# A change to a kernel

A Trainium2 kernel in raw Bass. Each change is traced through the code before it is run; then its result is given, and at the end why.

## The inputs

From the reference program:

~~~python
D_MODEL = 1024
BATCH = 1
SEQ = 2048
DEPTH = 1
N_META = 16
CONV_WIDTH = 512
CONV_K = 31
N_HEADS = 8
HEAD_DIM = 64
ATTN_WIDTH = N_HEADS * HEAD_DIM
Q_BLOCK = 128
N_GROUPS = 8
EXPERTS_PER_GROUP = 8
N_EXPERTS = N_GROUPS * EXPERTS_PER_GROUP
TOP_K = 2
D_EXPERT = 256
ROW_BLOCK = 256
RMS_EPS = 1e-6
LN_EPS = 1e-5
IN_SPLITS = (2 * CONV_WIDTH, ATTN_WIDTH, ATTN_WIDTH, ATTN_WIDTH, N_HEADS, D_MODEL, D_MODEL)
IN_COLS = sum(IN_SPLITS)
kernel_name = "hybrid_conformer_fox_hmoe_block"
_drawn_inputs = setup_inputs
def setup_inputs(seed: int = 0) -> dict:
    key = jax.random.key(seed)
    ks = jax.random.split(key, 24)
    f32 = jnp.float32
    nrm = lambda k, shape, scale: jax.random.normal(k, shape, f32) * scale
    return {
        "x": nrm(ks[0], (BATCH, SEQ, D_MODEL), 1.0),
        "meta": nrm(ks[1], (N_META, D_MODEL), 1.0),
        "norm1_g": 1.0 + nrm(ks[2], (DEPTH, D_MODEL), 0.02),
        "w_in": nrm(ks[3], (DEPTH, D_MODEL, IN_COLS), D_MODEL ** -0.5),
        "b_in": nrm(ks[4], (DEPTH, IN_COLS), 0.02),
        "dw_w": nrm(ks[5], (DEPTH, CONV_K, CONV_WIDTH), CONV_K ** -0.5),
        "dw_b": nrm(ks[6], (DEPTH, CONV_WIDTH), 0.02),
        "conv_ln_g": 1.0 + nrm(ks[7], (DEPTH, CONV_WIDTH), 0.02),
        "conv_ln_b": nrm(ks[8], (DEPTH, CONV_WIDTH), 0.02),
        "w_conv_out": nrm(ks[9], (DEPTH, CONV_WIDTH, D_MODEL), CONV_WIDTH ** -0.5),
        "b_conv_out": nrm(ks[10], (DEPTH, D_MODEL), 0.02),
        "q_norm_g": 1.0 + nrm(ks[11], (DEPTH, HEAD_DIM), 0.02),
        "k_norm_g": 1.0 + nrm(ks[12], (DEPTH, HEAD_DIM), 0.02),
        "b_forget": jax.random.uniform(ks[13], (DEPTH, N_HEADS), f32, 1.0, 3.0),
        "w_attn_out": nrm(ks[14], (DEPTH, ATTN_WIDTH, D_MODEL), ATTN_WIDTH ** -0.5),
        "w_out": nrm(ks[15], (DEPTH, D_MODEL, D_MODEL), D_MODEL ** -0.5),
        "norm2_g": 1.0 + nrm(ks[16], (DEPTH, D_MODEL), 0.02),
        "w_group": nrm(ks[17], (DEPTH, D_MODEL, N_GROUPS), D_MODEL ** -0.5),
        "b_group": nrm(ks[18], (DEPTH, N_GROUPS), 0.01),
        "w_router": nrm(ks[19], (DEPTH, D_MODEL, N_EXPERTS), D_MODEL ** -0.5),
        "b_router": nrm(ks[20], (DEPTH, N_EXPERTS), 0.01),
        "w_gate": nrm(ks[21], (DEPTH, N_EXPERTS, D_MODEL, D_EXPERT), D_MODEL ** -0.5),
        "w_up": nrm(ks[22], (DEPTH, N_EXPERTS, D_MODEL, D_EXPERT), D_MODEL ** -0.5),
        "w_down": nrm(ks[23], (DEPTH, N_EXPERTS, D_EXPERT, D_MODEL), D_EXPERT ** -0.5),
    }
def setup_inputs(seed=0):
    import zlib
    import numpy as np
    out = dict(_drawn_inputs(seed))
    spreads = {}
    factors = {'norm1_g': 3.673,
     'b_in': 2.807,
     'conv_ln_g': 3.786,
     'conv_ln_b': 4.315,
     'b_conv_out': 3.013,
     'q_norm_g': 6.257,
     'k_norm_g': 5.761,
     'norm2_g': 2.751,
     'b_group': 4.077,
     'b_router': 6.298}
    for name, (base, spread) in spreads.items():
        noise = np.random.default_rng([zlib.crc32(name.encode()), seed]).standard_normal(out[name].shape)
        drawn = base * np.exp(spread * noise) if base else spread * noise
        out[name] = __import__('jax').numpy.asarray(drawn.astype(out[name].dtype))
    for name, factor in factors.items():
        out[name] = (out[name] * factor).astype(out[name].dtype)
    return out
~~~

## The kernel

This version passes the check below. Parts that the changes do not touch are left out, as marked.

~~~python
from contextlib import ExitStack
import concourse.bass as bass
import concourse.mybir as mybir
from concourse.alu_op_type import AluOpType as ALU
F32 = mybir.dt.float32
F32R = mybir.dt.float32r
BF16 = mybir.dt.bfloat16
I32 = mybir.dt.int32
U32 = mybir.dt.uint32
ACT = mybir.ActivationFunctionType
AX = mybir.AxisListType
P = 128
# ... lines 13 to 26 left out
EXPERTS = GROUPS * PER_GROUP
DE = 256
# ... lines 29 to 42 left out
def register_waits(sem):
    passed = {}
    def wait(eng, semaphore, value):
        eng.wait_ge(semaphore, value)
        if not isinstance(value, int):
            key = str(eng.engine).split(".")[-1]
            if key not in passed:
                passed[key] = sem(f"waits_passed_{key}")
            eng.sem_inc(passed[key], 1)
    return wait
def raw(ap):
    return ap.bitcast(F32)
def pair_matmuls(pe, out, lhs, rhs, first, last):
    pe.matmul(out, lhs[0], rhs[0], start=first, stop=False)
    pe.matmul(out, lhs[0], rhs[1], start=False, stop=False)
    return pe.matmul(out, lhs[1], rhs[0], start=False, stop=last)
class FirstHead:
# ... lines 60 to 79 left out
    def load(self, sp, it, h, keys, q_hi, q_lo, decay):
        rows = slice(h * HD, (h + 1) * HD)
        for half in range(2):
            part = slice(half * HD, (half + 1) * HD)
            sp.dma_start(raw(keys[part, :]), self.qk_d[it + PAIRS, half, rows, :]).then_inc(self.loaded[h], 16)
        sp.dma_start(decay[:, :], self.decay_d[bass.ds(it * 2 + h, 1), :].to_broadcast([P, L]))\
          .then_inc(self.loaded[h], 16)
        for half in range(2):
            part = slice(half * HD, (half + 1) * HD)
            sp.dma_start(raw(q_hi[part, :]), self.qk_d[it, 0, rows, META:L]).then_inc(self.loaded[h], 16)
            sp.dma_start(raw(q_lo[part, :]), self.qk_d[it, 1, rows, META:L]).then_inc(self.loaded[h], 16)
def stage_project(nc, x, meta, norm1_g, w_in, b_in, dw_w, dw_b, q_norm_g, k_norm_g, b_forget,
                  conv_d, gate_d, qk_d, v_d, decay_d, first_head):
    with ExitStack() as ctx:
        def sb(name, shape, dt=F32):
            return ctx.enter_context(nc.sbuf_tensor("project_" + name, shape, dt))
        def sem(name):
            return nc.alloc_semaphore("project_" + name)
        wait = register_waits(sem)
# ... lines 99 to 118 left out
        bank = ctx.enter_context(nc.psum_tensor("project_bank", [P, 8, 512], F32))
# ... lines 120 to 265 left out
        def _(pool):
# ... lines 267 to 303 left out
            def split_w(n, b, loads, width=P):
# ... lines 305 to 308 left out
                nc.gpsimd.tensor_tensor(w_lo[:, b, :, 0:width], w_raw[:, b, :, 0:width],
                                        raw(w_hi[:, b, :, 0:width]), ALU.subtract).then_inc(w_split, 1)
# ... lines 311 to 325 left out
        def _(pe):
# ... lines 327 to 345 left out
            def project_rows(b, chunks, i, rows, width=P):
                at, size = chunks[i]
                for c in rows:
                    m = pair_matmuls(nc.tensor, bank[0:width, i, 0:size],
# ... lines 350 to 389 left out
            def pair_tile(it, b):
# ... lines 391 to 397 left out
                first = isinstance(it, int) and it == 0 and b == 0
                project(it * 2 + (N_FRONT + b), b, CHUNKS, (it * 2 + (N_FRONT + b), it * 2 + (2 * CT + b)),
                        between=lambda i: None if first and i == 0 else head_sum(5 * b + i - 1))
                if isinstance(it, int) and it * 2 + b == N_QK - 1:
# ... lines 402 to 420 left out
        def _(act):
# ... lines 422 to 436 left out
            def tokens_hi(p):
                act.wait_ge(xn_turned, p + 1)
                nc.scalar.activation(xnT_hi[:, :, token_cols(p)], turned_bank(p), ACT.Copy).then_inc(xn_hi_ready, 1)
# ... lines 440 to 483 left out
            def pair_tile(it, b):
# ... lines 485 to 490 left out
                def high_of(g):
                    at, size = CHUNKS[g % 5]
                    wait(act, qn_ready, it * 10 + (g + 1))
                    nc.scalar.activation(work[:, 1 + 2 * (g // 5 % 2), at:at + size].bitcast(F32R),
                                         work[:, 0, at:at + size], ACT.Copy).then_inc(q_hi_ready, 1)
                first = isinstance(it, int) and it * 2 + b == 0
                last = isinstance(it, int) and it * 2 + b == N_QK - 1
# ... lines 498 to 519 left out
            for it in range(0, N_V // 2):
                for b in range(2):
# ... lines 522 to 528 left out
                    for g in range(5):
# ... lines 530 to 532 left out
                        nc.scalar.activation(
                            value_half(b, 4 * g, tiles, 0).bitcast(F32R),
                            bank[:, 5 + r, 0:tiles * P].rearrange("p (t h e) -> p t h e", h=2, e=HD),
                            ACT.Copy).then_inc(v_hi_ready, 1)
# ... lines 537 to 552 left out
        def _(dve):
# ... lines 554 to 578 left out
            def tokens_lo(p):
                dve.wait_ge(xn_hi_ready, p + 1)
                nc.vector.tensor_tensor(xnT_lo[:, :, token_cols(p)], turned_bank(p), raw(xnT_hi[:, :, token_cols(p)]),
                                        ALU.subtract).then_inc(xn_lo_ready, 1)
# ... lines 583 to 643 left out
            def pair_tile(it, b):
                def low_of(g):
# ... lines 646 to 648 left out
                    nc.vector.tensor_tensor(work[:, slot + 1, at:at + size].bitcast(F32R),
                                            work[:, 0, at:at + size], work[:, slot, at:at + size],
                                            ALU.subtract).then_inc(q_lo_ready, 1)
                dve.wait_ge(qk_stored[b], it * 32 + 16)
                for i, (at, size) in enumerate(CHUNKS):
# ... lines 654 to 660 left out
                    if i >= 1 or not (isinstance(it, int) and it * 2 + b == 0):
                        low_of(g - 1)
                if isinstance(it, int) and it * 2 + b == N_QK - 1:
# ... lines 664 to 672 left out
            for it in range(0, N_V // 2):
                for b in range(2):
                    for g in range(5):
# ... lines 676 to 678 left out
                        nc.vector.tensor_tensor(
                            value_half(b, 4 * g, tiles, 1).bitcast(F32R),
                            bank[:, 5 + r, 0:tiles * P].rearrange("p (t h e) -> p t h e", h=2, e=HD),
                            value_half(b, 4 * g, tiles, 0), ALU.subtract).then_inc(v_lo_ready, 1)
# ... lines 683 to 694 left out
            nc.vector.scalar_tensor_tensor(out=work[0:HEADS, 0, 0:L], in0=work[0:HEADS, 0, 0:L], scalar=0.0,
                                           in1=work[0:HEADS, 1, 0:L], op0=ALU.min, op1=ALU.subtract)\
# ... lines 697 to 699 left out
            nc.vector.tensor_tensor_scan(work[0:HEADS, 1, 0:L], work[0:HEADS, 2, 0:L], work[0:HEADS, 0, 0:L],
                                         0.0, ALU.mult, ALU.subtract).then_inc(f_vec, 1)
W_CHUNKS = 2 * CT
class MergeStart:
    PAIR_BUFS = 4
    def __init__(self, ctx, nc, first_head, conv_ln_g, conv_ln_b, w_conv_out, b_conv_out, w_attn_out, conv_d, gate_d):
        def sb(name, shape, dt=F32):
            return ctx.enter_context(nc.sbuf_tensor("merge_" + name, shape, dt, side="right"))
        def sem(name):
            return ctx.enter_context(nc.semaphore("merge_" + name))
# ... lines 710 to 756 left out
def stage_attend(nc, first_head, merge, v_d, o_d, inv_d):
    with ExitStack() as ctx:
        def sb(name, shape, dt=F32):
            return ctx.enter_context(nc.sbuf_tensor("attend_" + name, shape, dt))
        def sem(name):
            return ctx.enter_context(nc.semaphore("attend_" + name))
        wait = register_waits(sem)
# ... lines 764 to 798 left out
        turned = sem("turned")
# ... lines 800 to 812 left out
        def before(it, j):
# ... lines 814 to 827 left out
        def _(sp):
# ... lines 829 to 831 left out
            def load_values(it, h):
                wait(sp, o_read, it * 16 + (8 * h + 8))
                sp.dma_start(raw(values[:, h, :, :]),
# ... lines 835 to 879 left out
        def _(pe):
            pe.sem_inc(turned, 1)
            pe.sem_inc(pv_done, 1)
            def score(it, u, g):
# ... lines 884 to 886 left out
                pe.wait_ge(s_read, before(it, j))
# ... lines 888 to 896 left out
            def turn(it, u, g):
# ... lines 898 to 902 left out
                pe.wait_ge(lo_done, before(it, j))
# ... lines 904 to 906 left out
                m.then_inc(turned, 1)
# ... lines 908 to 956 left out
        def _(act):
            act.sem_inc(exp_done, 2)
            act.sem_inc(o_read, 16)
            def exponentials(it, u):
                last = N_GROUP[u] - 1
                act.wait_ge(s_read, it * PAIR_GROUPS + (FIRST[u + 1] + 1))
                if u >= BUF:
                    wait(act, turned, it * PAIR_GROUPS + (FIRST[u - BUF + 1] + 1))
                elif u >= EXP_AHEAD or it == 0:
                    wait(act, turned, it * PAIR_GROUPS + 1)
                else:
                    wait(act, turned, it * PAIR_GROUPS + (FIRST[UNITS + u - BUF + 1] - PAIR_GROUPS + 1))
# ... lines 969 to 972 left out
            def high(it, u, g):
# ... lines 974 to 976 left out
                wait(act, turned, it * PAIR_GROUPS + (j + 2))
                nc.scalar.activation(pT[:, j % (LAG + 1), 0:n, 0, :],
                                     t_bank[:, j % 3, 0:n * P].rearrange("p (t q) -> p t q", q=P), ACT.Copy)\
                  .then_inc(hi_done, 1)
            def take_output(it, m):
                act.wait_ge(o_added, it * UNITS + (2 * m + 2))
                wait(act, pv_done, it * PAIR_GROUPS + (FIRST[2 * m + 2] + 1))
                nc.scalar.activation(o_raw[:, m % 2, :], o_bank[:, m % 2, :], ACT.Copy).then_inc(o_read, 1)
# ... lines 985 to 1012 left out
            nc.scalar.activation(merge.s_hi[:, :, :], merge.conv[:, :, :], ACT.Copy).then_inc(merge.s_hi_ready, 1)
        @block.vector
        def _(dve):
# ... lines 1016 to 1031 left out
            def low_part(it, u, g):
# ... lines 1033 to 1035 left out
                nc.vector.tensor_tensor(pT[:, j % (LAG + 1), 0:n, 1, :],
                                        t_bank[:, j % 3, 0:n * P].rearrange("p (t q) -> p t q", q=P),
                                        raw(pT[:, j % (LAG + 1), 0:n, 0, :]), ALU.subtract).then_inc(lo_done, 1)
# ... lines 1039 to 1042 left out
            def pair(it, more):
                for u, g in GROUP:
# ... lines 1045 to 1055 left out
                    if not more and (u, g) == (UNITS - AHEAD, 1):
                        dve.wait_ge(merge.mean_done, 1)
                        nc.vector.tensor_tensor(merge.conv[:, :, :], merge.conv[:, :, :],
                                                over_channels(s_bank[:, 0, :]), ALU.subtract)\
# ... lines 1060 to 1069 left out
            nc.vector.tensor_tensor(merge.s_lo[:, :, :], merge.conv[:, :, :], raw(merge.s_hi[:, :, :]), ALU.subtract)\
              .then_inc(merge.s_lo_ready, 1)
def stage_merge(nc, merge, o_d, inv_d, merged_d):
    PAIR_BUFS = merge.PAIR_BUFS
    PRODUCTS = 2 * DC
    with ExitStack() as ctx:
        def sb(name, shape, dt=F32):
            return ctx.enter_context(nc.sbuf_tensor("merge_" + name, shape, dt))
        def sem(name):
            return ctx.enter_context(nc.semaphore("merge_" + name))
        wait = register_waits(sem)
# ... lines 1081 to 1094 left out
        y_bank = ctx.enter_context(nc.psum_tensor("merge_y_bank", [P, 4, 512], F32))
# ... lines 1096 to 1113 left out
        def _(sp):
            def load_heads(c):
                cols = bass.ds(c * 512, 512)
                for h in range(2):
# ... lines 1118 to 1120 left out
                    rows = inv_d.rearrange("(o t h) n -> h o t n", h=2, o=1)[h][:, :, cols]
# ... lines 1122 to 1128 left out
            def chunk(c, first, more):
                for i in range(PRODUCTS):
# ... lines 1131 to 1145 left out
                    if i == PRODUCTS - 3 and more and not (isinstance(c, int) and c == TC - 2):
# ... lines 1147 to 1158 left out
        def _(pe):
# ... lines 1160 to 1164 left out
            def part(i, j, r, hi, lo):
                cols = slice(i % DC * P, (i % DC + 1) * P)
                return pair_matmuls(nc.tensor, y_bank[:, i % 4, :], (w_hi[:, r, cols], w_lo[:, r, cols]),
                                    (hi[:, j, :], lo[:, j, :]), j == 0, j == CT - 1)
            def product(c, i, rows, hi, lo):
                pe.wait_ge(y_taken, c * PRODUCTS + (i + 1))
                for j, r in enumerate(rows):
                    if isinstance(c, int) and c == 0 and i == DC:
# ... lines 1173 to 1202 left out
        def _(act):
            for s in m_stored:
                act.sem_inc(s, 16)
            def high(k):
                wait(act, merge.w_loaded[k], 16)
                nc.scalar.activation(w_hi[:, k, :], w_rooms[k % 6], ACT.Copy).then_inc(w_hi_ready, 1)
            def chunk(c, first, more):
                for half in range(2):
# ... lines 1211 to 1214 left out
                    nc.scalar.activation(o_hi[:, s, :], o_top[:, s, :], ACT.Copy).then_inc(o_hi_ready, 1)
# ... lines 1216 to 1229 left out
                nc.scalar.activation(s_hi[:, :, :], conv[:, :, :], ACT.Copy).then_inc(merge.s_hi_ready, 1)
# ... lines 1231 to 1234 left out
        def _(dve):
            dve.sem_inc(y_taken, 4)
            dve.sem_inc(merged, 2)
            def low(k):
                wait(dve, w_hi_ready, k + 1)
                nc.vector.tensor_tensor(w_lo[:, k, :], w_rooms[k % 6], raw(w_hi[:, k, :]), ALU.subtract)\
                  .then_inc(w_ready, 1)
            def gated(c, i):
# ... lines 1243 to 1246 left out
                if i < DC:
                    wait(dve, m_stored[t], c * 16 + 16)
                    nc.vector.scalar_tensor_tensor(out=m_sum[:, t, :], in0=y_bank[:, i % 4, :],
# ... lines 1250 to 1253 left out
                nc.vector.tensor_tensor(prod_a[:, t % 2, :], y_bank[:, i % 4, :], gate, ALU.mult).then_inc(y_taken, 1)
# ... lines 1255 to 1265 left out
            def low_heads(c, half):
                s = slice(2 * half, 2 * half + 2)
                wait(dve, o_hi_ready, c * 2 + (half + 1))
                nc.vector.tensor_tensor(o_lo[:, s, :], o_top[:, s, :], raw(o_hi[:, s, :]), ALU.subtract)\
                  .then_inc(o_lo_ready, 1)
            def centre(c):
                wait(dve, merge.mean_done, c + 1)
                nc.vector.tensor_tensor(conv[:, :, :], conv[:, :, :], over_channels(stat_bank[:, 0, :]), ALU.subtract)\
# ... lines 1274 to 1281 left out
            def low_conv(c):
                wait(dve, merge.s_hi_ready, c + 1)
                nc.vector.tensor_tensor(s_lo[:, :, :], conv[:, :, :], raw(s_hi[:, :, :]), ALU.subtract)\
# ... lines 1285 to 1311 left out
def stage_route(nc, x, norm2_g, w_out, w_group, b_group, w_router, b_router,
                merged_d, out, hn_d, table_d, jobs_d, first_weights):
    CHUNK = 4
    NC = NT // CHUNK
    R = GROUPS + EXPERTS
    with ExitStack() as ctx:
        def sb(name, shape, dt=F32):
            return ctx.enter_context(nc.sbuf_tensor("route_" + name, shape, dt))
        def sem(name):
            return ctx.enter_context(nc.semaphore("route_" + name))
        wait = register_waits(sem)
# ... lines 1323 to 1364 left out
        earlier = sb("earlier", [P, P], BF16)
# ... lines 1366 to 1418 left out
        def turned(n):
            return t_bank if n < NT - 1 else h_bank[:, n % 2 ^ 1]
        def over_chunks(tile, tail, after):
            for c in range(NC):
                for j in range(CHUNK):
# ... lines 1424 to 1426 left out
                    if j:
                        after(c, j - 1)
# ... lines 1429 to 1434 left out
        def _(sp):
            def load_tile(n, b):
                wait(sp, h_ready, n + 1)
                sp.dma_start(raw(m_lo[:, b, :, :]), merged_d[n]).then_inc(m_loaded[b], 16)
# ... lines 1439 to 1460 left out
            for e in range(2):
                first_weights.load_gate_up(sp, e, expert_of(e))
                first_weights.load_down(sp, room_of(e), expert_of(e))
# ... lines 1464 to 1503 left out
        def _(pe):
            pe.wait_ge(consts_ready, 11)
            def turn(c, j):
# ... lines 1507 to 1510 left out
                for i in range(DC):
                    m = nc.tensor.transpose(turned(n)[:, i // 4, (i % 4) * P:(i % 4 + 1) * P],
                                            hn_sb[:, j % 2, i * P:(i + 1) * P], ident[:, :])
                m.then_inc(hn_turned, 1)
            def tile(c, j):
                n = c * CHUNK + j
                b = j % 2
                first = isinstance(c, int) and j == 0
                pe.wait_ge(m_lo_ready, n + 1)
                pe.wait_ge(h_ready, n + 1)
                for half in range(2):
                    cols = slice(512 * half, 512 * (half + 1))
                    for i in range(DC):
                        if first and half == 0:
                            pe.wait_ge(w_ready, i + 1)
                        m = pair_matmuls(nc.tensor, h_bank[:, b, half, :], (m_hi[:, b, i, :], m_lo[:, b, i, :]),
                                         (w_hi[:, i, cols], w_lo[:, i, cols]), i == 0, i == DC - 1)
                m.then_inc(h_done, 1)
            def logits(c, first, end):
                pe.wait_ge(hn_lo_ready, c * CHUNK + (end + 1))
                pe.wait_ge(w_ready, DC + 1)
                cols = slice(first * P, end * P)
                for i in range(DC):
                    m = pair_matmuls(nc.tensor, r_bank[0:R, cols], (r_hi[:, i, :], r_lo[:, i, :]),
                                     (hnT_hi[:, i, cols], hnT_lo[:, i, cols]), i == 0, i == DC - 1)
# ... lines 1536 to 1566 left out
        def _(act):
            for s in stored:
                act.sem_inc(s, 32)
            def high_m(c, j):
                n = c * CHUNK + j
                wait(act, m_loaded[j % 2], c * 32 + (16 * (j // 2) + 16))
                nc.scalar.activation(m_hi[:, j % 2, :, :], raw(m_lo[:, j % 2, :, :]), ACT.Copy).then_inc(m_hi_ready, 1)
            for k in range(DC):
# ... lines 1575 to 1577 left out
                nc.scalar.activation(w_hi[:, k, :], w_raw[:, k % 4, :], ACT.Copy).then_inc(w_hi_ready, 1)
            wait(act, r_loaded, 32)
            nc.scalar.activation(r_hi[:, :, :], r_raw[:, :, :], ACT.Copy).then_inc(w_hi_ready, 1)
            wait(act, param_loaded, 48)
            def high(c, j):
                n = c * CHUNK + j
                wait(act, hn_turned, n + 1)
                nc.scalar.activation(hnT_hi[:, :, j * P:(j + 1) * P],
                                     turned(n)[:, :, :].rearrange("p b (c t) -> p (b c) t", t=P), ACT.Copy)\
# ... lines 1587 to 1623 left out
        def _(dve):
            dve.sem_inc(h_ready, 2)
            dve.sem_inc(hn_lo_ready, 1)
            def low_m(c, j):
                wait(dve, m_hi_ready, c * CHUNK + (j + 1))
                nc.vector.tensor_tensor(m_lo[:, j % 2, :, :], raw(m_lo[:, j % 2, :, :]), raw(m_hi[:, j % 2, :, :]),
                                        ALU.subtract).then_inc(m_lo_ready, 1)
            for k in range(DC):
# ... lines 1632 to 1634 left out
                nc.vector.tensor_tensor(w_lo[:, k, :], w_raw[:, k % 4, :], raw(w_hi[:, k, :]), ALU.subtract)\
                  .then_inc(w_ready, 1)
            wait(dve, w_hi_ready, DC + 1)
            nc.vector.tensor_tensor(r_lo[:, :, :], r_raw[:, :, :], raw(r_hi[:, :, :]), ALU.subtract)\
# ... lines 1639 to 1641 left out
            def lower(c, j):
                n = c * CHUNK + j
                wait(dve, hn_hi_ready, n + 1)
                nc.vector.tensor_tensor(hnT_lo[:, :, j * P:(j + 1) * P],
                                        turned(n)[:, :, :].rearrange("p b (c t) -> p (b c) t", t=P),
                                        raw(hnT_hi[:, :, j * P:(j + 1) * P]), ALU.subtract).then_inc(hn_lo_ready, 1)
# ... lines 1648 to 1683 left out
            def choose(c):
# ... lines 1685 to 1703 left out
                step(v.tensor_tensor(e(0), groups, wide(s(0)), ALU.subtract))
# ... lines 1705 to 1715 left out
                step(v.tensor_tensor(s(5), s(2), s(1), ALU.subtract))
# ... lines 1717 to 1734 left out
                cols = bass.ds(c * CHUNK, CHUNK)
                v.tensor_copy(weight[:, 0, cols], s(8)).then_inc(weight_step, 1)
                v.tensor_tensor(weight[:, 1, cols], s(8), s(6), ALU.mult).then_inc(weight_step, 1)
# ... lines 1738 to 1743 left out
            def find_slots(c):
# ... lines 1745 to 1747 left out
                cols = bass.ds(c * CHUNK, CHUNK)
                v.tensor_copy(entry_now[:, :, :, 0], entry[:, :, cols]).then_inc(slots_ready, 1)
                wait(dve, weight_step, c * 2 + 2)
                v.tensor_copy(entry_now[:, :, :, 1].bitcast(F32), weight[:, :, cols]).then_inc(slots_ready, 1)
# ... lines 1752 to 1790 left out
            final(v.tensor_tensor(job_f[:, 2:3], lane[:, :], job_f[:, 1:2], ALU.subtract), 9)
            final(v.tensor_scalar(job_f[:, 3:4], job_f[:, 2:3], float(P), float(P), ALU.mult, ALU.add), 10)
            final(v.tensor_copy(job[:, 0:1], job_f[:, 0:1]), 11)
            final(v.tensor_scalar(job[:, 3:4], job[:, 0:1], 3, None, ALU.arith_shift_right), 12)
            final(v.tensor_copy(job_f[:, 4:5], job[:, 3:4]), 13)
            final(v.tensor_scalar(job_f[:, 5:6], job_f[:, 4:5], float(1 - EXPERTS), None, ALU.mult), 14)
            v.scalar_tensor_tensor(out=job[:, 2:3], in0=job_f[:, 0:1], scalar=float(GROUPS), in1=job_f[:, 5:6],
                                   op0=ALU.mult, op1=ALU.add).then_inc(final_step, 1)
            v.tensor_copy(job[:, 1:2], job_f[:, 3:4]).then_inc(final_step, 1)
            v.tensor_copy(job_count[:, :], r_bank[0:1, EXPERTS - 1:EXPERTS]).then_inc(final_step, 1)
def room_of(n):
    return (n + 1) % 3
def uses_of_room(n):
    return sum(room_of(m) == room_of(n) for m in range(n + 1))
class ExpertWeights:
    def __init__(self, ctx, nc, w_gate, w_up, w_down):
        self.sources = w_gate, w_up, w_down
        self.gate_up = ctx.enter_context(nc.sbuf_tensor("weights_gate_up", [P, 2, 2, DC, DE], F32))
        self.down = ctx.enter_context(nc.sbuf_tensor("weights_down", [P, 2, DE // P, D], F32))
        self.down_rooms = {1: self.down[:, 0, :, :], 2: self.down[:, 1, :, :]}
        self.gate_up_loaded = [ctx.enter_context(nc.semaphore(f"weights_gate_up_loaded{b}")) for b in range(2)]
        self.down_loaded = [ctx.enter_context(nc.semaphore(f"weights_down_loaded{b}")) for b in range(3)]
    def load_gate_up(self, eng, b, e):
        for k, w in enumerate(self.sources[0:2]):
            eng.dma_start(self.gate_up[:, b, k, :, :], w[e].rearrange("(p c) n -> p c n", c=DC))\
               .then_inc(self.gate_up_loaded[b], 16)
    def load_down(self, eng, b, e):
        eng.dma_start(self.down_rooms[b], self.sources[2][e].rearrange("(p c) n -> p c n", c=DE // P))\
           .then_inc(self.down_loaded[b], 16)
def stage_experts(nc, weights, hn_d, table_d, jobs_d, out):
    HC = DE // P
    KH = DC // 2
    LISTS = 8
    with ExitStack() as ctx:
        def sb(name, shape, dt=F32):
            return ctx.enter_context(nc.sbuf_tensor("experts_" + name, shape, dt))
        def sem(name):
            return ctx.enter_context(nc.semaphore("experts_" + name))
        wait = register_waits(sem)
        gu_raw = weights.gate_up
        gu_hi = sb("gu_hi", [P, 2, 2, DC, DE], F32R)
        gu_lo = sb("gu_lo", [P, 2, 2, DC, DE], F32R)
        down_raw = weights.down_rooms
        down_raw[0] = sb("down_room", [P, HC, D])[:, :, :]
        rows = sb("rows", [P, 3, D])
        xT_hi = sb("xT_hi", [P, 2, DC, P], F32R)
        xT_lo = sb("xT_lo", [P, 2, DC, P], F32R)
        xT = sb("xT", [P, 2, DC, P])
# ... lines 1839 to 1844 stand in the diff
        columns = sb("columns", [P, MORE_JOBS + 3, 2], I32)
        job_sb = sb("job_sb", [1, 2 + 3 * MORE_JOBS], I32)
        from_row = sb("from_row", [P, 3], I32)
        sofar_row = sb("sofar_row", [P, 2], I32)
        to_row = sb("to_row", [P, 2, 2], I32)
        ident = sb("ident_e", [P, P])
        gu_bank = ctx.enter_context(nc.psum_tensor("experts_gu_bank", [P, 2, 512], F32))
        x_bank = ctx.enter_context(nc.psum_tensor("experts_x_bank", [P, 2, 512], F32))
        y_bank = ctx.enter_context(nc.psum_tensor("experts_y_bank", [P, 2, 2, 512], F32))
        consts_ready = sem("consts_ready_e")
        table_loaded = sem("table_loaded")
        rows_zeroed = sem("rows_zeroed")
        jobs_loaded = sem("jobs_loaded")
        gu_loaded = weights.gate_up_loaded
        down_loaded = weights.down_loaded
        columns_loaded = sem("columns_loaded")
        rows_loaded = [sem(f"rows_loaded{i}") for i in range(3)]
        index_ready = sem("index_ready")
        x_turned = sem("x_turned")
        x_hi_ready = sem("x_hi_ready")
        x_lo_ready = sem("x_lo_ready")
        gu_hi_ready = sem("gu_hi_ready")
        gu_lo_ready = sem("gu_lo_ready")
        gu_done = sem("gu_done")
        silu_ready = sem("silu_ready")
# ... lines 1870 to 1875 stand in the diff
        to_row_ready = sem("to_row_ready")
        y_scattered = [sem("y_scattered0"), sem("y_scattered1")]
        y_free = sem("y_free")
        last_list_ready = sem("last_list_ready")
        sofar_loaded = [sem("sofar_loaded0"), sem("sofar_loaded1")]
        pair_passed = {name: sem(f"pair_passed_{name}") for name in ("SP", "Pool", "PE", "Activation", "DVE")}
        block = ctx.enter_context(nc.Block(no_gpsimd_drain=True))
        table_rows = table_d.rearrange("(r e) o -> r e o", e=EXPERTS)
        def over_first_jobs(step):
            for n in range(EXPERTS - 1):
                step(n, n % 2, n // 2, min(n, 3), min(EXPERTS - 1 - n, 3))
        def room(n, b):
            return room_of(n) if isinstance(n, int) and n < EXPERTS else b
        def times_loaded(n, b, q):
            if isinstance(n, int) and n < EXPERTS:
                return uses_of_room(n)
            return q + (uses_of_room(EXPERTS - 2 + b) + 1 - EXPERTS // 2)
        def freed(n):
            return n if isinstance(n, int) and n < EXPERTS else n + 1
        def further_count(eng):
            wait(eng, jobs_loaded, 16)
            count = eng.value_load(job_sb[0:1, 0:1], min_val=0, max_val=MORE_JOBS)
            if eng is nc.vector:
                with eng.If(count > 0):
                    wait(eng, columns_loaded, count * 16)
            return count
        def over_further_jobs(eng, count, parts):
            key = str(eng.engine).split(".")[-1]
            with eng.Fori(0, MORE_JOBS // LISTS) as many:
                with eng.If(many * LISTS < count + 1):
                    with eng.Fori(0, LISTS // 2) as few:
                        i = many * (LISTS // 2) + few
                        with eng.If(i * 2 < count + 1):
                            for b in range(2):
                                for ahead, part in parts:
                                    at = b + ahead
                                    job = i * 2 + (EXPERTS + at), at % 2, i + (EXPERTS // 2 + at // 2)
                                    if at < 0:
                                        part(*job)
                                    else:
                                        with eng.If(i * 2 + at < count):
                                            part(*job)
                            eng.sem_inc(pair_passed[key], 1)
                    eng.sem_inc(pair_passed[key], 1)
        @block.sync
        def _(sp):
# ... lines 1922 to 1926 left out
            def load_down(n, b, e):
                wait(sp, down_done, freed(n))
                weights.load_down(sp, room(n, b), e)
            wait(sp, rows_loaded[room_of(0)], 16)
# ... lines 1931 to 1948 left out
            def expert_of_further(n):
                j = (n - EXPERTS) * 3 + 1
                return sp.value_load(job_sb[0:1, j:j + 1] if isinstance(j, int) else job_sb[0:1, bass.ds(j, 1)],
                                     min_val=0, max_val=EXPERTS - 1)
            def further_gate_up(n, b, q):
                e = expert_of_further(n)
                if isinstance(n, int):
# ... lines 1956 to 1966 left out
        def _(pool):
# ... lines 1968 to 2003 left out
            def step(n, b, q, before, after):
                if after == 3:
                    gather(n + 3, 1 - b)
                if before >= 1:
                    gather_sofar(n - 1, 1 - b)
                if before >= 3:
                    scattered(1 - b, q + (b - 2))
                if before >= 2:
# ... lines 2012 to 2031 left out
            scatter_sum(EXPERTS - 1, 1)
            over_further_jobs(pool, count, [
                (2, lambda n, b, q: gather(n, b)), (0, lambda n, b, q: scattered(1 - b, q + (b - 1))),
                (0, lambda n, b, q: scatter_sum(n, b))])
            even = MORE_JOBS * 2 - 2
            for b in range(2):
                wait(pool, y_scattered[b], ((count + (1 - b)) & even) * 8 + 8 * EXPERTS)
        @block.tensor
        def _(pe):
            pe.sem_inc(x_turned, 2)
            pe.sem_inc(gu_done, 2)
            pe.sem_inc(down_done, 2)
            pe.sem_inc(hidden_turned, 2)
            pe.wait_ge(consts_ready, 2)
            def turn_rows(n, b, q):
                r = room(n, b)
                pe.wait_ge(rows_loaded[r], times_loaded(n, b, q) * 16)
                pe.wait_ge(x_lo_ready, n + 1)
                by_chunk = rows[:, r, :].rearrange("t (p c) -> t c p", c=DC)
                for c in range(DC):
                    m = nc.tensor.transpose(x_bank[:, c // 4, (c % 4) * P:(c % 4 + 1) * P], by_chunk[:, c, :],
                                            ident[:, :])
                m.then_inc(x_turned, 1)
            def gate_up(n, b, half):
                pe.wait_ge(gu_lo_ready, n * 2 + (5 + half))
                if half == 0:
                    pe.wait_ge(x_lo_ready, n + 2)
                for c in range(KH * half, KH * (half + 1)):
                    m = pair_matmuls(nc.tensor, gu_bank[:, b, :], (xT_hi[:, b, c, :], xT_lo[:, b, c, :]),
                                     (gu_hi[:, b, :, c, :], gu_lo[:, b, :, c, :]), c == 0, c == DC - 1)
                if half:
                    m.then_inc(gu_done, 1)
            def gate_up_plain(n, b, q):
                pe.wait_ge(gu_loaded[b], q * 32 + 32)
                pe.wait_ge(x_lo_ready, n + 2)
                for c in range(DC):
                    m = nc.tensor.matmul(gu_bank[:, b, :], xT[:, b, c, :], gu_raw[:, b, :, c, :],
                                         start=c == 0, stop=c == DC - 1)
                m.then_inc(gu_done, 1)
            def turn_hidden(n, b):
                pe.wait_ge(hidden_ready, n + 2)
                by_chunk = hidden[:, b, :].rearrange("t (p c) -> t c p", c=HC)
                for c in range(HC):
                    m = nc.tensor.transpose(gu_bank[:, b, c * P:(c + 1) * P], by_chunk[:, c, :], ident[:, :])
                m.then_inc(hidden_turned, 1)
# ... lines 2077 to 2089 stand in the diff
                    turn_rows(n + 1, 1 - b, q + b)
                gate_up(n, b, 0)
                if before >= 1:
                    turn_hidden(n - 1, 1 - b)
                gate_up(n, b, 1)
                if before >= 1:
                    down(n - 1, 1 - b, q + (b - 1))
            turn_rows(0, 0, 0)
            over_first_jobs(step)
            count = further_count(pe)
            gate_up(EXPERTS - 1, 1, 0)
            turn_hidden(EXPERTS - 2, 0)
            gate_up(EXPERTS - 1, 1, 1)
            with pe.If(count > 0):
                turn_rows(EXPERTS, 0, EXPERTS // 2)
            down(EXPERTS - 2, 0, EXPERTS // 2 - 1)
            turn_hidden(EXPERTS - 1, 1)
            over_further_jobs(pe, count, [
                (0, gate_up_plain), (1, turn_rows), (-1, down), (0, lambda n, b, q: turn_hidden(n, b))])
        @block.scalar
        def _(act):
            act.sem_inc(hidden_ready, 1)
            def high_gate_up(n, b, q, half):
                if half == 0:
                    wait(act, gu_loaded[b], q * 32 + 32)
                    wait(act, gu_done, n + 1)
                cut = slice(KH * half, KH * (half + 1))
                nc.scalar.activation(gu_hi[:, b, :, cut, :], gu_raw[:, b, :, cut, :], ACT.Copy)\
                  .then_inc(gu_hi_ready, 1)
            def high_x(n, b):
                wait(act, x_turned, n + 3)
                wait(act, gu_done, n + 1)
                nc.scalar.activation(xT_hi[:, b, :, :], x_bank[:, :, :].rearrange("p k (c t) -> p (k c) t", t=P),
                                     ACT.Copy).then_inc(x_hi_ready, 1)
            def gate(n, b):
                wait(act, gu_done, n + 3)
                wait(act, hidden_ready, n + 1)
                nc.scalar.activation(silu[:, :], gu_bank[:, b, 0:DE], ACT.Silu).then_inc(silu_ready, 1)
# ... lines 2128 to 2138 stand in the diff
                if before >= 1:
                    take_hidden(n - 1, 1 - b)
                if after >= 1:
                    high_gate_up(n + 1, 1 - b, q + b, 1)
            high_gate_up(0, 0, 0, 0)
            high_gate_up(0, 0, 0, 1)
# ... lines 2145 to 2150 stand in the diff
                take_hidden(n, b)
            further_products(EXPERTS - 1, 1, EXPERTS // 2 - 1)
            over_further_jobs(act, further_count(act), [(0, further_products)])
        @block.vector
        def _(dve):
            dve.sem_inc(x_lo_ready, 1)
            dve.sem_inc(gu_lo_ready, 4)
            dve.sem_inc(y_ready, 2)
            def index(n, b, entries):
                r = room(n, b)
                wait(dve, x_turned, freed(n))
                nc.vector.tensor_copy(from_row[:, r:r + 1], entries[..., 0]).then_inc(index_ready, 1)
            def lower_gate_up(n, b, half):
                wait(dve, gu_hi_ready, n * 2 + (1 + half))
                cut = slice(KH * half, KH * (half + 1))
                nc.vector.tensor_tensor(gu_lo[:, b, :, cut, :], gu_raw[:, b, :, cut, :],
                                        raw(gu_hi[:, b, :, cut, :]), ALU.subtract).then_inc(gu_lo_ready, 1)
            def lower_x(n, b):
                wait(dve, x_hi_ready, n + 1)
                nc.vector.tensor_tensor(xT_lo[:, b, :, :], x_bank[:, :, :].rearrange("p k (c t) -> p (k c) t", t=P),
                                        raw(xT_hi[:, b, :, :]), ALU.subtract).then_inc(x_lo_ready, 1)
            def take_x(n, b):
                wait(dve, x_turned, n + 3)
                wait(dve, gu_done, n + 1)
                nc.vector.tensor_copy(xT[:, b, :, :], x_bank[:, :, :].rearrange("p k (c t) -> p (k c) t", t=P))\
                  .then_inc(x_lo_ready, 1)
            def times_up(n, b):
                wait(dve, silu_ready, n + 1)
# ... lines 2179 to 2184 stand in the diff
                wait(dve, y_free, n + 1)
                nc.vector.tensor_copy(to_row[:, b:b + 1, :], entries).then_inc(to_row_ready, 1)
            def add_y(n, b, q):
                wait(dve, down_done, n + 3)
                wait(dve, sofar_loaded[b], q * 16 + 16)
                wait(dve, to_row_ready, n + 1)
                nc.vector.scalar_tensor_tensor(out=y_sb[:, b, :], in0=y_bank[:, b, :, :].rearrange("p k n -> p (k n)"),
                                               scalar=to_row[:, b, 1:2].bitcast(F32), in1=sofar[:, b, :],
                                               op0=ALU.mult, op1=ALU.add).then_inc(y_ready, 1)
            def weigh_y(n, b, q):
                wait(dve, down_done, n + 3)
                wait(dve, to_row_ready, n + 1)
                nc.vector.tensor_scalar(y_sb[:, b, :], y_bank[:, b, :, :].rearrange("p k n -> p (k n)"),
                                        to_row[:, b, 1:2].bitcast(F32), None, ALU.mult).then_inc(y_ready, 1)
            def list_of(n):
                return table[:, n:n + 1, :]
            def step(n, b, q, before, after):
                if before >= 1:
                    times_up(n - 1, 1 - b)
                if after == 3:
                    index(n + 3, 1 - b, list_of(n + 3))
                if before >= 1:
                    take_sofar_list(n - 1, 1 - b, list_of(n - 1))
# ... lines 2208 to 2216 stand in the diff
            index(0, 0, list_of(0))
            index(1, 1, list_of(1))
            index(2, 0, list_of(2))
            lower_gate_up(0, 0, 0)
            lower_gate_up(0, 0, 1)
            lower_x(0, 0)
            def further_list(n):
                j = n - (EXPERTS - 1)
                return columns[:, j:j + 1, :] if isinstance(j, int) else columns[:, bass.ds(j, 1), :]
            over_first_jobs(step)
            nc.vector.tensor_copy(columns[:, 0:1, :], list_of(EXPERTS - 1)).then_inc(last_list_ready, 1)
            count = further_count(dve)
            with dve.If(count > 0):
                index(EXPERTS, 0, further_list(EXPERTS))
            times_up(EXPERTS - 2, 0)
# ... lines 2232 to 2237 stand in the diff
            with dve.If(count > 0):
                take_x(EXPERTS, 0)
            take_list(EXPERTS - 2, 0, list_of(EXPERTS - 2))
            add_y(EXPERTS - 2, 0, EXPERTS // 2 - 1)
            wait(dve, last_list_ready, 1)
            def further_index(n, b, q):
                index(n, b, further_list(n))
            def further_rows(n, b, q):
                take_list(n, b, further_list(n))
            over_further_jobs(dve, count, [
                (2, further_index), (0, lambda n, b, q: times_up(n, b)), (1, lambda n, b, q: take_x(n, b)),
                (-1, further_rows), (-1, weigh_y)])
def hybrid_block(nc, x, meta, norm1_g, w_in, b_in, dw_w, dw_b, conv_ln_g, conv_ln_b, w_conv_out, b_conv_out,
                 q_norm_g, k_norm_g, b_forget, w_attn_out, w_out, norm2_g, w_group, b_group, w_router,
                 b_router, w_gate, w_up, w_down, out):
    def scratch(name, shape, dt=F32):
        return nc.dram_tensor(name, shape, dt)[:]
    conv_d = scratch("conv_d", [TC, P, CT, 512])
    gate_d = scratch("gate_d", [TC, P, 2 * DC, 512])
    qk_d = scratch("qk_d", [2 * PAIRS, 2, P, L])
    v_d = scratch("v_d", [PAIRS, P, KT * 2 * P])
    decay_d = scratch("decay_d", [HEADS, L])
    o_d = scratch("o_d", [2, TC, P, PAIRS, 512])
    inv_d = scratch("inv_d", [HEADS, SEQ])
    merged_d = scratch("merged_d", [NT, P, DC, P])
    hn_d = scratch("hn_d", [SEQ, D])
    table_d = scratch("table_d", [SEQ * EXPERTS, 2], I32)
    jobs_d = scratch("jobs_d", [1, 1 + 3 * MORE_JOBS], I32)
    with ExitStack() as through_merge:
        first_head = FirstHead(through_merge, nc, qk_d, decay_d)
        with nc.cleanup_on_exit():
            stage_project(nc, x[0], meta, norm1_g[0], w_in[0], b_in[0], dw_w[0], dw_b[0], q_norm_g[0], k_norm_g[0],
                          b_forget[0], conv_d, gate_d, qk_d, v_d, decay_d, first_head)
        merge = MergeStart(through_merge, nc, first_head, conv_ln_g[0], conv_ln_b[0], w_conv_out[0], b_conv_out[0],
                           w_attn_out[0], conv_d, gate_d)
        stage_attend(nc, first_head, merge, v_d, o_d, inv_d)
        stage_merge(nc, merge, o_d, inv_d, merged_d)
    with ExitStack() as ctx:
        weights = ExpertWeights(ctx, nc, w_gate[0], w_up[0], w_down[0])
        stage_route(nc, x[0], norm2_g[0], w_out[0], w_group[0], b_group[0], w_router[0], b_router[0], merged_d,
                    out[0], hn_d, table_d, jobs_d, weights)
        stage_experts(nc, weights, hn_d, table_d, jobs_d, out[0])
_INS = ["x", "meta", "norm1_g", "w_in", "b_in", "dw_w", "dw_b", "conv_ln_g", "conv_ln_b", "w_conv_out",
        "b_conv_out", "q_norm_g", "k_norm_g", "b_forget", "w_attn_out", "w_out", "norm2_g", "w_group",
# ... lines 2282 to 2301 left out
~~~

## The check

Each version is built for the chip and then run in the instruction-level simulator with its race detector on. The run must end, and the outputs must be finite and agree with the reference within bounds. A version can fail by a data race, a semaphore race, a deadlock, NaN or inf, wrong values, a read of memory that it has not written, or a refusal by the build. The simulator fills memory that was never written with NaN and refuses most reads of bytes that still belong to an earlier tile.

## Change 1, to the kernel above

~~~diff
--- before.py
+++ after.py
@@ -1839,6 +1839,10 @@
         silu = sb("silu", [P, DE])
         hidden = sb("hidden", [P, 2, DE])
         hT = sb("hT", [P, 2, HC, P])
+        hT_hi = sb("hT_hi", [P, 2, HC, P], F32R)
+        hT_lo = sb("hT_lo", [P, 2, HC, P], F32R)
+        down_hi = sb("down_hi", [P, 2, HC, 512], F32R)
+        down_lo = sb("down_lo", [P, 2, HC, 512], F32R)
         y_sb = sb("y_sb", [P, 2, D])
         sofar = sb("sofar", [P, 2, D])
         table = sb("table", [P, EXPERTS, 2], I32)
@@ -1870,6 +1874,9 @@
         hidden_ready = sem("hidden_ready")
         hidden_turned = sem("hidden_turned")
         hT_ready = sem("hT_ready")
+        hT_lo_ready = sem("hT_lo_ready")
+        down_hi_ready = sem("down_hi_ready")
+        down_lo_ready = sem("down_lo_ready")
         down_done = sem("down_done")
         y_ready = sem("y_ready")
         sofar_row_ready = sem("sofar_row_ready")
@@ -2077,13 +2084,21 @@
             def down(n, b, q):
                 r = room(n, b)
                 pe.wait_ge(down_loaded[r], times_loaded(n, b, q) * 16)
-                pe.wait_ge(hT_ready, n + 1)
+                pe.wait_ge(hT_ready, n * 2 + 2 if isinstance(n, int) and n < EXPERTS - 1 else n + EXPERTS)
                 pe.wait_ge(y_ready, n + 1)
-                for half in range(2):
+                first_job = isinstance(n, int) and n < EXPERTS - 1
+                for half in (1, 0):
                     cols = slice(512 * half, 512 * (half + 1))
+                    if half == 0 and first_job:
+                        pe.wait_ge(hT_lo_ready, n + 1)
+                        pe.wait_ge(down_lo_ready, n + 1)
                     for c in range(HC):
-                        m = nc.tensor.matmul(y_bank[:, b, half, :], hT[:, b, c, :], down_raw[r][:, c, cols],
-                                             start=c == 0, stop=c == HC - 1)
+                        if half == 0 and first_job:
+                            m = pair_matmuls(nc.tensor, y_bank[:, b, 0, :], (hT_hi[:, b, c, :], hT_lo[:, b, c, :]),
+                                             (down_hi[:, b, c, :], down_lo[:, b, c, :]), c == 0, c == HC - 1)
+                        else:
+                            m = nc.tensor.matmul(y_bank[:, b, half, :], hT[:, b, c, :], down_raw[r][:, c, cols],
+                                                 start=c == 0, stop=c == HC - 1)
                 m.then_inc(down_done, 1)
             def step(n, b, q, before, after):
                 if after >= 1:
@@ -2128,11 +2143,21 @@
             def take_hidden(n, b):
                 wait(act, hidden_turned, n + 3)
                 wait(act, down_done, n + 1)
-                nc.scalar.activation(hT[:, b, :, :], gu_bank[:, b, 0:DE].rearrange("p (c t) -> p c t", t=P),
-                                     ACT.Copy).then_inc(hT_ready, 1)
+                turned = gu_bank[:, b, 0:DE].rearrange("p (c t) -> p c t", t=P)
+                if isinstance(n, int) and n < EXPERTS - 1:
+                    nc.scalar.activation(hT_hi[:, b, :, :], turned, ACT.Copy).then_inc(hT_ready, 1)
+                    nc.scalar.activation(hT[:, b, :, :], turned, ACT.Copy).then_inc(hT_ready, 1)
+                else:
+                    nc.scalar.activation(hT[:, b, :, :], turned, ACT.Copy).then_inc(hT_ready, 1)
+            def high_down(n, b):
+                wait(act, down_loaded[room_of(n)], uses_of_room(n) * 16)
+                wait(act, down_done, n + 1)
+                nc.scalar.activation(down_hi[:, b, :, :], down_raw[room_of(n)][:, :, 0:512], ACT.Copy)\
+                  .then_inc(down_hi_ready, 1)
             def step(n, b, q, before, after):
                 if before >= 1:
                     gate(n - 1, 1 - b)
+                    high_down(n - 1, 1 - b)
                 if after >= 1:
                     high_x(n + 1, 1 - b)
                     high_gate_up(n + 1, 1 - b, q + b, 0)
@@ -2145,6 +2170,7 @@
             high_x(0, 0)
             over_first_jobs(step)
             gate(EXPERTS - 2, 0)
+            high_down(EXPERTS - 2, 0)
             take_hidden(EXPERTS - 2, 0)
             def further_products(n, b, q):
                 gate(n, b)
@@ -2179,6 +2205,14 @@
                 wait(dve, hidden_turned, n + 1)
                 nc.vector.tensor_tensor(hidden[:, b, :], silu[:, :], gu_bank[:, b, DE:2 * DE], ALU.mult)\
                   .then_inc(hidden_ready, 1)
+            def lower_down(n, b):
+                wait(dve, down_hi_ready, n + 1)
+                nc.vector.tensor_tensor(down_lo[:, b, :, :], down_raw[room_of(n)][:, :, 0:512], raw(down_hi[:, b, :, :]),
+                                        ALU.subtract).then_inc(down_lo_ready, 1)
+            def lower_hidden(n, b):
+                wait(dve, hT_ready, n * 2 + 1)
+                nc.vector.tensor_tensor(hT_lo[:, b, :, :], gu_bank[:, b, 0:DE].rearrange("p (c t) -> p c t", t=P),
+                                        raw(hT_hi[:, b, :, :]), ALU.subtract).then_inc(hT_lo_ready, 1)
             def take_sofar_list(n, b, entries):
                 nc.vector.tensor_copy(sofar_row[:, b:b + 1], entries[..., 0]).then_inc(sofar_row_ready, 1)
             def take_list(n, b, entries):
@@ -2208,9 +2242,14 @@
                 if before >= 2:
                     take_list(n - 2, b, list_of(n - 2))
                     add_y(n - 2, b, q - 1)
+                if before >= 1:
+                    lower_down(n - 1, 1 - b)
                 if after >= 1:
                     lower_x(n + 1, 1 - b)
                     lower_gate_up(n + 1, 1 - b, 0)
+                if before >= 1:
+                    lower_hidden(n - 1, 1 - b)
+                if after >= 1:
                     lower_gate_up(n + 1, 1 - b, 1)
             nc.vector.memset(rows[:, :, :], 0.0).then_inc(rows_zeroed, 1)
             wait(dve, table_loaded, 16)
@@ -2232,6 +2271,8 @@
             take_sofar_list(EXPERTS - 2, 0, list_of(EXPERTS - 2))
             take_list(EXPERTS - 3, 1, list_of(EXPERTS - 3))
             add_y(EXPERTS - 3, 1, EXPERTS // 2 - 2)
+            lower_down(EXPERTS - 2, 0)
+            lower_hidden(EXPERTS - 2, 0)
             with dve.If(count > 1):
                 index(EXPERTS + 1, 1, further_list(EXPERTS + 1))
             times_up(EXPERTS - 1, 1)
~~~

### Trace

1. Hunks in order.
   - Buffers: `hT_hi`, `hT_lo` ([P,2,2,128]) and `down_hi`, `down_lo` ([P,2,2,512]), all F32R.
   - Semaphores: `hT_lo_ready`, `down_hi_ready`, `down_lo_ready`.
   - PE `down`: new `hT_ready` count, halves in order 1, 0; half 0 of jobs 0..62 becomes `pair_matmuls`.
   - ACT `take_hidden`: two reads of `gu_bank[:, b, 0:DE]` for jobs 0..62. New `high_down`, called in `step`.
   - ACT tail: `high_down(62, 0)`.
   - DVE: new `lower_down`, `lower_hidden`.
   - DVE `step`: both placed around `lower_x` and `lower_gate_up`.
   - DVE tail: both for job 62.

2. Space. Per partition: `gate_up`, `gu_hi`, `gu_lo` 3 x 32768 = 98304; `down` 16384 and `down_room` 8192; `rows` 12288; `xT`, `xT_hi`, `xT_lo` 24576; `silu`, `hidden`, `hT` 5120; `y_sb`, `sofar` 16384; `table`, `ident` 1024. That is 182272. The new buffers add 4096 + 16384 = 20480, giving 202752. `columns` and `job_sb` depend on `MORE_JOBS`, whose line is left out; at 32 they add about 0.7 KB. The Trainium skill's SBUF page gives about 208 KiB usable, 212992 bytes, so some 9 KB remain. The earlier stages' `ExitStack` blocks have ended.

3. Operands. `lower_hidden` has one PSUM input (`gu_bank`) and one SBUF input; `lower_down` has two SBUF inputs, both starting at partition 0. The moving operand `down_hi[:, b, c, :]` is 512 wide and fills one bank, `y_bank[:, b, 0, :]`. `hT_hi[:, b, c, :]` is 128 by 128. The F32R outputs and the `raw()` reads have matching shapes. No illegal operand.

4. Does the `hT_ready` count stay consistent? Jobs 0..62 add 2 each: job 0 ends at 2, job 31 at 64, job 62 at 126. `down(n)` waits `n * 2 + 2`: 2, 64, 126. Job 63 adds one, 127, and the other branch waits `n + EXPERTS` = 127; job 64 needs 128. In the further loop `n` is a register expression, so `isinstance` fails and that branch is used, as ACT's `take_hidden` also chooses. Exact throughout.

5. New counts. `high_down` and `lower_down` run for jobs 0..61 in steps 1..62 and for 62 in the tail: 63 increments. `down(62)` waits for 63. `lower_hidden` also gives 63. Job 63 waits for none of them.

6. Can `down_raw` be replaced under its new readers? `load_down` waits `down_done` at `freed(n)`; for n = 3 that is 3, meaning 2 initial plus job 0. `down(0)` waited `down_lo_ready` 1, which follows `lower_down(0)`, which waited `down_hi_ready` 1. Both readers precede the reload. The new ACT wait, `uses_of_room(n) * 16`, is 16 for job 0 and 32 for job 3; the next load of that room cannot issue before `down(n)`, so no later increment can meet that wait.

7. Reuse of the new pairs. `high_down(n)` waits `down_done` n + 1, so job n - 2 has finished with slot b: at n = 2, 3 = 2 + job 0. `take_hidden` carries the same wait, and `hT_lo` follows it through `hT_ready`. `down_lo` follows through `down_hi_ready`. Every PE read is after its writer: plain `hT` at 2n + 2, the halves at `hT_lo_ready` and `down_lo_ready`.

8. Deadlock? Middle trip m = 10. ACT: `gate(9)`, `high_down(9)`, `high_x(11)`, `high_gate_up(11,0)`, `take_hidden(9)`, `high_gate_up(11,1)`. DVE: `times_up(9)`, `add_y(8)`, `lower_down(9)`, `lower_x(11)`, `lower_gate_up(11,0)`, `lower_hidden(9)`, `lower_gate_up(11,1)`. PE: `turn_rows(11)`, `gate_up(10)` half 0, `turn_hidden(9)`, half 1, `down(9)`. `add_y(8)` needs `down(8)`, whose low halves came in DVE step 9. `take_hidden(9)` needs `turn_hidden(9)`, which needs `times_up(9)` and the previous trip's `lower_gate_up(10,0)`. `lower_hidden(9)` needs only the first copy of `take_hidden(9)`. No cycle on these queues. SP's order of loads is left out, so where it issues `load_down` cannot be checked.

9. First trip and tail. At n = 0 `before` is 0, so none of the new calls run. In the tail `lower_hidden(62)` needs `take_hidden(62)`, after `turn_hidden(62)`, after `gate_up(63,0)`, whose `gu_lo_ready` 131 = 4 + 126 + 1 came in DVE step 62. `take_x(64)` stands later on DVE and does not block it.

10. Is `gu_bank` overwritten before `lower_hidden` reads it? The next PE write to slot b is `gate_up(n + 2, b, 0)`, behind `down(n)` on the PE queue. `down(n)` waits `hT_lo_ready` n + 1. For job 62 the next user is `gate_up_plain(64)`, also after `down(62)`. No write conflicts.

11. Do two engines access one PSUM bank unordered? ACT issues

    `nc.scalar.activation(hT_hi[:, b, :, :], turned, ACT.Copy).then_inc(hT_ready, 1)`
    `nc.scalar.activation(hT[:, b, :, :], turned, ACT.Copy).then_inc(hT_ready, 1)`

    and DVE waits `wait(dve, hT_ready, n * 2 + 1)`. For job 0 the wait is 1, met by the first copy. The second copy then starts reading `gu_bank[:, 0, 0:256]` just as `lower_hidden(0)` reads the same columns, on all 128 partitions. `gu_bank` is [P,2,512] of fp32, so slot 0 is one 2 KiB bank. DVE has no wait for value 2, and ACT has none on `hT_lo_ready`.

12. Does it matter that both are reads? The Trainium skill's PSUM page says that ScalarE and VectorE on one bank and quadrant collide, reads against reads included, that the hardware does not arbitrate, and that the readers mostly get wrong data. Printed pairs such as `high_x`/`lower_x` and `gate`/`times_up` have one ACT read, and DVE waits for its end. This pair alone has a second ACT read left open after the signal. The overlap recurs for jobs 0..62 unless DVE arrives late. A detector that counts only pairs with a write would let it through.

13. Weighing. Space, counts, reuse and queue order close. The values are a three-product split and would agree. The one fault met is the unordered ACT and DVE access to a `gu_bank` bank, first at job 0: a PSUM bank conflict. The forecast is a data race of that kind, with real doubt over whether the check flags two reads.

Verdict before the run: it fails with a data race (chance of passing: 45 in 100).

### Result

The version failed with a data race.

~~~text
PsumBankConflict: PSUM bank conflict (core 0): DVE READ(experts_gu_bank) and the earlier Activation READ(experts_gu_bank) both use PSUM bank 0, partitions 0-31, and nothing orders them: the earlier instruction is Activation instruction #1068 and engine DVE is only synchronized with Activation instructions through #1067.
Prior Instruction I-24651 : ACT Activation out=[dt.float32@experts_hT_set:[[512, 128], [1, 256]]] in=[dt.float32@experts_gu_bank_set:[[1024, 128], [1, 256]], 0, 1, 0] func=ActivationFunctionType.Copy  update:S[experts_hT_ready]++1
Current Instruction I-25828 : DVE TensorTensor wait:S[experts_hT_ready]>=1 out=[dt.float32r@experts_hT_lo_set:[[512, 128], [1, 256]]] in=[dt.float32@experts_gu_bank_set:[[1024, 128], [1, 256]], dt.float32@experts_hT_hi_set:[[512, 128], [1, 256]]] op=AluOpType.subtract  update:S[experts_hT_lo_ready]++1
~~~

## Trying a fix

Step 11 found it: Activation #1068, job 0's copy into `experts_hT_set`, raises `hT_ready` to 2, while `lower_hidden` waits for 1 and so knows ACT only through #1067. DVE must wait for both copies, `n * 2 + 2`; `high_x`/`lower_x` and `gate`/`times_up` already wait fully.

~~~diff
--- before.py
+++ after.py
@@ -2211,5 +2211,5 @@
                                         ALU.subtract).then_inc(down_lo_ready, 1)
             def lower_hidden(n, b):
-                wait(dve, hT_ready, n * 2 + 1)
+                wait(dve, hT_ready, n * 2 + 2)
                 nc.vector.tensor_tensor(hT_lo[:, b, :, :], gu_bank[:, b, 0:DE].rearrange("p (c t) -> p c t", t=P),
                                         raw(hT_hi[:, b, :, :]), ALU.subtract).then_inc(hT_lo_ready, 1)
~~~

The count becomes 2 for job 0 and 126 for job 62, exactly what both ACT copies give, so DVE reads the bank after ACT has left it. The second copy needs nothing from DVE beyond what the first needed, so no cycle arises, and no buffer is added. The remaining risk is a later fault hidden so far, such as `high_down` blocking ACT against the left-out load order on SP. That seems unlikely, so passing is expected. Chance of passing: 88 in 100.

The patched version stopped with an error in the simulator.

~~~text
RuntimeError: Attempt to update semaphore #145 experts_waits_passed_DVE but uncleared and last updated by attend_waits_passed_SP
~~~

### A second try, on top of the first

The first fault is gone; another that it hid now shows. Semaphore #145, taken for `experts_waits_passed_DVE`, still holds what `attend_waits_passed_SP` left. `register_waits` takes such a semaphore only at an engine's first register-valued wait, after all the named ones; on DVE that is `wait(eng, columns_loaded, count * 16)`. The change's lines for `hT_lo_ready`, `down_hi_ready` and `down_lo_ready` put three more before it, likely moving it from a clean number onto #145. The other `waits_passed` semaphores move too, so dropping one may not suffice. The repair must signal without new semaphores: ACT counts `high_down` and both copies on `hT_ready`, and DVE counts `times_up`, `lower_down` and `lower_hidden` on `hidden_ready`, three per job through 62. Nothing printed clears what `attend` leaves, and its allocation is left alone.

~~~diff
--- before.py
+++ after.py
@@ -1875,7 +1875,4 @@
         hidden_turned = sem("hidden_turned")
         hT_ready = sem("hT_ready")
-        hT_lo_ready = sem("hT_lo_ready")
-        down_hi_ready = sem("down_hi_ready")
-        down_lo_ready = sem("down_lo_ready")
         down_done = sem("down_done")
         y_ready = sem("y_ready")
@@ -1898,4 +1895,6 @@
                 return uses_of_room(n)
             return q + (uses_of_room(EXPERTS - 2 + b) + 1 - EXPERTS // 2)
+        def three_each(n, at):
+            return n * 3 + at if isinstance(n, int) and n < EXPERTS - 1 else n + (at + 2 * (EXPERTS - 1))
         def freed(n):
             return n if isinstance(n, int) and n < EXPERTS else n + 1
@@ -2077,5 +2076,5 @@
                 m.then_inc(gu_done, 1)
             def turn_hidden(n, b):
-                pe.wait_ge(hidden_ready, n + 2)
+                pe.wait_ge(hidden_ready, three_each(n, 2))
                 by_chunk = hidden[:, b, :].rearrange("t (p c) -> t c p", c=HC)
                 for c in range(HC):
@@ -2085,5 +2084,5 @@
                 r = room(n, b)
                 pe.wait_ge(down_loaded[r], times_loaded(n, b, q) * 16)
-                pe.wait_ge(hT_ready, n * 2 + 2 if isinstance(n, int) and n < EXPERTS - 1 else n + EXPERTS)
+                pe.wait_ge(hT_ready, three_each(n, 3 if isinstance(n, int) and n < EXPERTS - 1 else 1))
                 pe.wait_ge(y_ready, n + 1)
                 first_job = isinstance(n, int) and n < EXPERTS - 1
@@ -2091,6 +2090,5 @@
                     cols = slice(512 * half, 512 * (half + 1))
                     if half == 0 and first_job:
-                        pe.wait_ge(hT_lo_ready, n + 1)
-                        pe.wait_ge(down_lo_ready, n + 1)
+                        pe.wait_ge(hidden_ready, three_each(n, 4))
                     for c in range(HC):
                         if half == 0 and first_job:
@@ -2139,5 +2137,5 @@
             def gate(n, b):
                 wait(act, gu_done, n + 3)
-                wait(act, hidden_ready, n + 1)
+                wait(act, hidden_ready, three_each(n, 1))
                 nc.scalar.activation(silu[:, :], gu_bank[:, b, 0:DE], ACT.Silu).then_inc(silu_ready, 1)
             def take_hidden(n, b):
@@ -2154,5 +2152,5 @@
                 wait(act, down_done, n + 1)
                 nc.scalar.activation(down_hi[:, b, :, :], down_raw[room_of(n)][:, :, 0:512], ACT.Copy)\
-                  .then_inc(down_hi_ready, 1)
+                  .then_inc(hT_ready, 1)
             def step(n, b, q, before, after):
                 if before >= 1:
@@ -2207,11 +2205,11 @@
                   .then_inc(hidden_ready, 1)
             def lower_down(n, b):
-                wait(dve, down_hi_ready, n + 1)
+                wait(dve, hT_ready, three_each(n, 1))
                 nc.vector.tensor_tensor(down_lo[:, b, :, :], down_raw[room_of(n)][:, :, 0:512], raw(down_hi[:, b, :, :]),
-                                        ALU.subtract).then_inc(down_lo_ready, 1)
+                                        ALU.subtract).then_inc(hidden_ready, 1)
             def lower_hidden(n, b):
-                wait(dve, hT_ready, n * 2 + 2)
+                wait(dve, hT_ready, three_each(n, 3))
                 nc.vector.tensor_tensor(hT_lo[:, b, :, :], gu_bank[:, b, 0:DE].rearrange("p (c t) -> p c t", t=P),
-                                        raw(hT_hi[:, b, :, :]), ALU.subtract).then_inc(hT_lo_ready, 1)
+                                        raw(hT_hi[:, b, :, :]), ALU.subtract).then_inc(hidden_ready, 1)
             def take_sofar_list(n, b, entries):
                 nc.vector.tensor_copy(sofar_row[:, b:b + 1], entries[..., 0]).then_inc(sofar_row_ready, 1)
~~~

The stage takes as many semaphores as the passing kernel, so the lazy ones should regain their numbers. Job 62 ends at 189 on `hT_ready` and 190 on `hidden_ready`; job 63 reaches 190 and 191, as both branches of `three_each` give. The gate of job n now also waits for `lower_hidden` of job n - 1, whose ACT input came a step earlier, so no cycle arises. A miscounted wait or a fault in the further jobs remains the risk, a modest one. Chance of passing: 87 in 100.

The patched version passed the check.

The pass confirms that DVE's wait for both copies orders the bank reads and that the version without the three new semaphores builds and runs; it was not run on a chip. That their removal restored the clean numbers is inferred: the allocator and the clearing are not printed. `gate` now also waits for `lower_hidden` of the job before, an order that neither fault called for. The wait for both copies cures the bank conflict. Removing the three semaphores only avoids the second error: nothing that clears `attend_waits_passed_SP` was added. The second try's words that the repair must signal without new semaphores say more than is shown, since clearing the leftover or taking the late semaphores otherwise was not tried.

## Why change 1 failed

Two rules decide it. The first is in the check's message and on the PSUM page of the Trainium skill: two engines in one bank and the same 32-partition quadrant need an order, reads included. Before the change `take_hidden` read the bank once and DVE did not read it again until a later product had been written.

The second is in the simulator's error: a semaphore may not be updated by a new owner while it is uncleared since its last one. Before the change the experts stage took three fewer semaphores, and none of its late ones met such a leftover in the passing run. The likely reason is the number that each received. That error came only once the bank conflict was out of the way.

A chip would be harmed if the two bank reads overlap: the PSUM page measured ScalarE reads against VectorE reads in one bank and quadrant, which raise `PSUM_COLLISION` and mostly return wrong data. This kernel was not run on a chip.

The trace in hindsight. The forecast was right about the first fault. Step 11 decided it, and step 12 supplied the rule for two reads. The first result settles the doubt of steps 12 and 13: the checker does flag two reads.

Recounted for change 1: 202752 bytes before `columns`, `job_sb`, `from_row`, `sofar_row` and `to_row`, `hT_ready` 126 after job 62 and 127 after job 63, 63 increments each on `down_hi_ready`, `down_lo_ready` and `hT_lo_ready`, and `gu_lo_ready` 131. In the patched version `hT_ready` is 189 after job 62 and 190 after job 63, and `hidden_ready` 190 and 191.

Step 2 guessed `MORE_JOBS`, and step 8 left the order of SP's loads open because those lines are left out. The trace named no second fault: step 1 lists three new semaphores, and steps 4 and 5 follow counts, but no step asks which hardware semaphores the stage then takes, or whether an earlier stage left them uncleared.

To carry over. When a change makes one engine read a PSUM bank twice and another engine read that bank too, check that each of those reads is ordered against the other engine's, in either direction. Here that means a wait count that covers the last ACT read, not only the one that produces the operand. When it also adds semaphores, check which ones are taken after them and what earlier stages left there.
